# A change to a kernel

A Trainium2 kernel in Tile for eight cores. Each change is traced through the code before it is run; then its result is given, and at the end why.

## The inputs

From the reference program:

~~~python
D_MODEL = 2048
BATCH = 1
SEQ = 256
DEPTH = 1
CHUNK = 64
HEAD_DIM = 64
D_SSD = D_MODEL
D_RWKV = D_MODEL
D_MIX = D_SSD + D_RWKV
SSD_HEADS = D_SSD // HEAD_DIM
SSD_GROUPS = 4
SSD_HPG = SSD_HEADS // SSD_GROUPS
SSD_STATE = 128
CONV_WIDTH = 4
D_XBC = D_SSD + 2 * SSD_GROUPS * SSD_STATE
RWKV_HEADS = D_RWKV // HEAD_DIM
DECAY_LORA = 96
AAA_LORA = 96
GATE_LORA = 256
D_RWKV_IN = 3 * D_RWKV + DECAY_LORA + AAA_LORA + GATE_LORA
D_IN = D_SSD + D_XBC + SSD_HEADS + D_RWKV_IN
D_FF = -(-8 * D_MODEL // (3 * 256)) * 256
RMS_EPS = 1e-6
GATED_NORM_EPS = 1e-5
GN_EPS = 64e-5
kernel_name = "hymba_style_ssd_rwkv7_hybrid_block"
_first_inputs = setup_float32
_narrow_inputs = setup_float32
~~~

The reference program's inputs, by name, type and shape, before any split over the cores:

~~~text
x: bfloat16 [1, 256, 2048]
norm1_g: bfloat16 [1, 2048]
w_in: bfloat16 [1, 2048, 11744]
ssd_conv_w: bfloat16 [1, 4, 3072]
ssd_conv_b: bfloat16 [1, 3072]
ssd_dt_bias: bfloat16 [1, 32]
ssd_A_log: bfloat16 [1, 32]
ssd_D: bfloat16 [1, 32]
ssd_norm_g: bfloat16 [1, 2048]
rwkv_mu: bfloat16 [1, 6592]
rwkv_w0: bfloat16 [1, 2048]
rwkv_w2: bfloat16 [1, 96, 2048]
rwkv_a0: bfloat16 [1, 2048]
rwkv_a2: bfloat16 [1, 96, 2048]
rwkv_g2: bfloat16 [1, 256, 2048]
rwkv_k_k: bfloat16 [1, 2048]
rwkv_k_a: bfloat16 [1, 2048]
rwkv_r_k: bfloat16 [1, 2048]
rwkv_gn_w: bfloat16 [1, 2048]
rwkv_gn_b: bfloat16 [1, 2048]
w_out: bfloat16 [1, 4096, 2048]
norm2_g: bfloat16 [1, 2048]
w_gate: bfloat16 [1, 2048, 5632]
w_up: bfloat16 [1, 2048, 5632]
w_down: bfloat16 [1, 5632, 2048]
norm_f_g: bfloat16 [2048]
~~~

## The kernel

This version passes the check below. Parts that the changes do not touch are left out, as marked.

~~~python
import numpy as np
import ml_dtypes
import concourse.bass as bass
import concourse.tile as tile
from concourse import mybir
F32 = mybir.dt.float32
BF = mybir.dt.bfloat16
AF = mybir.ActivationFunctionType
OP = mybir.AluOpType
AX = mybir.AxisListType
GROUPS = [list(range(8))]
ALL8 = ("core_a", "core_b", "hbm")
D = 2048
O_Z, O_XS, O_B, O_C, O_DT = 0, 2048, 4096, 4608, 5120
O_R = 5152
O_K, O_V, O_L = O_R + 2048, O_R + 4096, O_R + 6144
DC = 0.6065306597126334
PR_G1, PR_MU, PR_MUL = 0, 8, 11
PR_W0, PR_A0, PR_KK, PR_KA, PR_RK, PR_CBX, PR_CWX, PR_CBB, PR_CWB, PR_SNG = 0, 1, 2, 3, 4, 5, 6, 10, 11, 15
def input_shard_spec():
    s8 = (None, ALL8)
    return {
        "ssd_dt_bias": s8, "ssd_A_log": s8, "ssd_D": s8, "ssd_norm_g": s8,
        "rwkv_w0": s8, "rwkv_a0": s8, "rwkv_k_k": s8, "rwkv_k_a": s8, "rwkv_r_k": s8,
        "rwkv_gn_w": s8, "rwkv_gn_b": s8,
        "rwkv_w2": (None, None, ALL8), "rwkv_a2": (None, None, ALL8), "rwkv_g2": (None, None, ALL8),
        "w_gate": (None, None, ALL8), "w_up": (None, None, ALL8), "w_down": (None, ALL8, None),
    }
def _consts():
    i = np.arange(128)
    cols, off = [], {}
    def add(name, a):
        off[name] = (sum(c.shape[1] for c in cols), a.shape[1])
        cols.append(a.astype(np.float32))
    s, t = i[:, None], i[None, :]
    add("ident", np.eye(128))
# ... lines 37 to 44 left out
    add("mask16", (s // 8) == np.arange(16)[None, :])
    for cg in range(8):
        e = np.zeros((128, 128))
        e[i, (i % 16) * 8 + cg] = 1.0
        add("E%d" % cg, e)
    add("cgsel", ((t % 8) == s) * 1.0)
    return np.concatenate(cols, axis=1).astype(ml_dtypes.bfloat16), off
def kernel(tc, ins, outs):
    nc = tc.nc
    out = outs[0]
    V, S, G, T, SP = nc.vector, nc.scalar, nc.gpsimd, nc.tensor, nc.sync
# ... lines 56 to 63 left out
    pm_dram = nc.inline_tensor(pm, name="kpair")
    from contextlib import ExitStack
    with ExitStack() as es:
        es.enter_context(nc.allow_non_contiguous_dma(reason="small parameter loads"))
# ... lines 68 to 74 left out
        def psA(name, shape=(128, 512), dt=F32):
            return pA.tile(list(shape), dt, name=name, tag="a")
        def psB(name, shape=(128, 512), dt=F32):
            return pB.tile(list(shape), dt, name=name, tag="b")
        def st(name, shape, dt=BF):
            return wp.tile(list(shape), dt, name=name)
        def st0(name, shape, dt=BF):
            return p0.tile(list(shape), dt, name=name)
        def stt(tag, name, shape, dt=BF, bufs=2):
            return wp.tile(list(shape), dt, name=name, tag=tag, bufs=bufs)
        def wtile(name, shape, off, dt=BF):
            return wt.tile(list(shape), dt, name=name, offset=off)
        O_WL, O_X, O_XT = 49152, 49152 + 2304, 49152 + 2304 + 8192
        O_LOR, O_CS = O_XT + 8192, O_XT + 12288
        def after(a, b):
            tc.add_manual_dep(a.ins, b.ins.name, mybir.DependencyInfo(mybir.DependencyClass.Sync, mybir.DependencyReason.DATA), reason="pace")
# ... lines 91 to 104 left out
        S.dma_start(out=cst[:, 0:130], in_=c_dram[:, 0:130])
        S.dma_start(out=prow[PR_G1:PR_G1 + 8, :], in_=ins["norm1_g"][0, :].rearrange("(r c) -> r c", c=256))
        def C(name):
            o, n = coff[name]
            return cst[:, o:o + n]
        ident = C("ident")
        pid = SP.partition_id()
        grp = pid // 2
        mu, cw, cb = ins["rwkv_mu"], ins["ssd_conv_w"], ins["ssd_conv_b"]
        SP.dma_start(out=prow[PR_MU:PR_MU + 3, :], in_=mu[0, 0:6144].rearrange("(j c) -> j c", j=3)[:, bass.ds(pid * 256, 256)])
        SP.dma_start(out=prow[PR_MUL:PR_MUL + 1, 0:64], in_=mu[0:1, bass.ds(pid * (-64) + 6528, 64)])
        w_in = ins["w_in"][0].rearrange("(k p) c -> p k c", p=128)
        wL = wtile("wL", [128, 16, 68], O_WL)
        SP.dma_start(out=wL[:, :, 0:64], in_=w_in[:, :, bass.ds(pid * (-64) + (O_L + 384), 64)])
        SP.dma_start(out=wL[:, :, 64:68], in_=w_in[:, :, bass.ds(pid * 4 + O_DT, 4)])
        wreg = {}
        def wload(name, base):
            t = wtile(name, [128, 16, 256], len(wreg) * 8192)
            wreg[name] = t
            ds = []
            for q in range(2):
                ds.append(SP.dma_start(out=t[:, q * 8:(q + 1) * 8, :], in_=w_in[:, q * 8:(q + 1) * 8, bass.ds(pid * 256 + base, 256)]))
            return t, ds
        wK, _ = wload("wK", O_K)
        wR, _ = wload("wR", O_R)
        G.dma_start(out=small[64:68, 0:1], in_=ins["ssd_dt_bias"][0, :].unsqueeze(1))
        G.dma_start(out=small[64:68, 1:2], in_=ins["ssd_A_log"][0, :].unsqueeze(1))
        for r, n in ((PR_W0, "rwkv_w0"), (PR_A0, "rwkv_a0"), (PR_KK, "rwkv_k_k"), (PR_KA, "rwkv_k_a"), (PR_RK, "rwkv_r_k")):
            G.dma_start(out=prow2[r:r + 1, :], in_=ins[n][:, :])
        w2p, a2p, g2p = st("w2p", [128, 2, 256]), st("a2p", [128, 2, 256]), st("g2p", [128, 4, 256])
        V.memset(w2p[:], 0.0)
        V.memset(a2p[:], 0.0)
        V.memset(g2p[64:128], 0.0)
        w2, a2_, g2 = ins["rwkv_w2"], ins["rwkv_a2"], ins["rwkv_g2"]
        SP.dma_start(out=w2p[0:32, 0, :], in_=w2[0, 64:96, :])
        SP.dma_start(out=w2p[0:64, 1, :], in_=w2[0, 0:64, :])
        SP.dma_start(out=a2p[0:64, 0, :], in_=a2_[0, 32:96, :])
        SP.dma_start(out=a2p[32:64, 1, :], in_=a2_[0, 0:32, :])
        wV, vd = wload("wV", O_V)
        SP.dma_start(out=prow3[PR_CBX:PR_CBX + 1, :], in_=cb[0:1, bass.ds(pid * 256, 256)])
        SP.dma_start(out=prow3[PR_CWX:PR_CWX + 4, :], in_=cw[0, :, bass.ds(pid * 256, 256)])
        SP.dma_start(out=prow3[PR_SNG:PR_SNG + 1, :], in_=ins["ssd_norm_g"][:, :])
        bco = grp * 128 + (pid % 2) * 512
        SP.dma_start(out=prow3[PR_CBB:PR_CBB + 1, 0:128], in_=cb[0:1, bass.ds(bco + 2048, 128)])
        SP.dma_start(out=prow3[PR_CWB:PR_CWB + 4, 0:128], in_=cw[0, :, bass.ds(bco + 2048, 128)])
        nh = st0("nh", [128, 8], F32)
        V.memset(nh[:], -0.5)
        def rsqrt(dst, src, scale, eps, n, behind=None):
            ts = V.tensor_scalar(dst, src, scale, eps, op0=OP.mult, op1=OP.add)
            if behind is not None:
                after(ts, behind)
            return G.tensor_tensor(dst, dst, nh[:, 0:n], op=OP.pow)
        junk = st0("junk", [128, 256])
        ss = st("ss", [128, 2, 2], F32)
        rs = st("rs", [128, 2], F32)
        sc = st("sc", [128, 2], F32)
        u = x_sb
        xj = xT[:].rearrange("p a b -> p (a b)")
        HD = D // 2
        S.activation(xj[:, 0:HD], x_sb[:, 0, 0:HD], AF.Square, accum_out=ss[:, 0, 0:1])
        V.tensor_tensor_reduce(out=xj[:, HD:D], in0=x_sb[:, 0, HD:], in1=x_sb[:, 0, HD:], scale=1.0, scalar=0.0,
                               op0=OP.mult, op1=OP.add, accum_out=ss[:, 0, 1:2])
        S.activation(xj[:, D:2 * D], x_sb[:, 1, :], AF.Square, accum_out=ss[:, 1, 0:1])
        V.tensor_tensor(sc[:, 0:1], ss[:, 0, 0:1], ss[:, 0, 1:2], op=OP.add)
        pow0 = rsqrt(rs[:, 0:1], sc[:, 0:1], 1.0 / D, 1e-6, 1)
        def gset(dst, val):
            after(G.memset(dst, val), pow0)
        pcp = psB("pcp", [128, 2, 32], BF)
        for i in range(2):
            T.transpose(pcp[:, i, :], prow[:, i * 128:(i + 1) * 128], ident[0:32, 0:32])
        pca = st("pca", [128, 2, 32], F32)
        V.tensor_copy(pca[:], pcp[:])
        pda = st("pda", [128, 2, 4], F32)
        V.tensor_scalar(pda[:], pca[:, :, PR_MU:PR_MU + 4], -1.0, 1.0, op0=OP.mult, op1=OP.add)
        for tt in range(2):
            tps = []
            for hf in range(2):
                us_ = u[:, tt, hf * HD:(hf + 1) * HD], x_sb[:, tt, hf * HD:(hf + 1) * HD]
                if tt and hf:
                    S.activation(*us_, AF.Copy, scale=rs[:, tt:tt + 1])
                else:
                    ul = V.tensor_scalar(*us_, rs[:, tt:tt + 1], None, op0=OP.mult)
                tp = psA("tp", [128, 8, 128], BF)
                for k in range(8):
                    T.transpose(tp[:, k, :], u[:, tt, (hf * 8 + k) * 128:(hf * 8 + k + 1) * 128], ident)
                tps.append(tp)
            if tt == 0:
                rsqrt(rs[:, 1:2], ss[:, 1, 0:1], 1.0 / D, 1e-6, 1, ul)
            for hf in range(2):
                tp = tps[hf]
                for q in range(2):
                    r0 = PR_G1 + hf * 4
                    na = 0 if q == 0 or tt == 0 else 4
                    for k in range(na):
                        S.activation(xT[:, hf * 8 + 1 + 2 * k, tt * 128:(tt + 1) * 128], tp[:, 1 + 2 * k, :], AF.Copy, scale=pca[:, 1, r0 + k:r0 + k + 1])
                    if na < 4:
                        b0 = q + 2 * na
                        V.tensor_tensor(
                            xT[:, hf * 8 + b0:hf * 8 + 8:2, tt * 128:(tt + 1) * 128], tp[:, b0:8:2, :],
                            pca[:, q, r0 + na:r0 + 4].unsqueeze(2).to_broadcast([128, 4 - na, 128]), op=OP.mult)
        def proj(ps, w, c0, m=128, ks=range(16)):
            for k in ks:
                T.matmul(ps[0:m, :], w[:, k, c0:c0 + m], xT[:, k, :], start=(k == 0), stop=(k == 15))
        def shift_gen(name, w, row, r, pss=None):
# ... lines 209 to 211 left out
            for i in range(2):
                if pss:
                    ps = pss[i]
                else:
                    ps = psA(name + "ps", [128, 256])
                    proj(ps, w, i * 128, ks=range(8))
                    yield
                    proj(ps, w, i * 128, ks=range(8, 16))
                S.activation(a[:, i, :], ps[:], AF.Copy, scale=pda[:, i, row:row + 1])
                V.tensor_scalar(b[:, i, 1:257], ps[:], pca[:, i, PR_MU + row:PR_MU + row + 1], None, op0=OP.mult)
                V.tensor_tensor(r[:, i, :], a[:, i, :], b[:, i, 0:256], op=OP.add)
                yield
        psL = psA("psL", [128, 256])
        psK = [psA("k0ps", [128, 256]) for _ in range(2)]
        lk = ((psL, wL, 0, 68), (psK[0], wK, 0, 128), (psK[1], wK, 128, 128))
        for tt, b in ((0, 0), (0, 1), (1, 0), (0, 2), (1, 1), (1, 2)):
            ps, w, c0, m = lk[b]
            cols = slice(tt * 128, tt * 128 + 128)
            for k in range(16):
                T.matmul(ps[0:m, cols], w[:, k, c0:c0 + m], xT[:, k, cols], start=(k == 0), stop=(k == 15))
        lb = st("lb", [64, 257])
        V.memset(lb[:, 0:1], 0.0)
# ... lines 234 to 245 left out
        for _ in shift_gen("k0", wK, 1, kk0, psK):
# ... lines 247 to 254 left out
        def P(i, r):
            return pc[:, i, r:r + 1]
        pcp = psB("pcp2", [128, 2, 32], BF)
        for i in range(2):
# ... lines 259 to 270 left out
        for tt in range(2):
            for i in range(2):
                T.matmul(pn[:, tt, 2 * i:2 * i + 2], ksq[:, i, tt * 128:(tt + 1) * 128], C("hsel"), start=True, stop=True)
        rn2 = st("rn2", [128, 2, 4], F32)
        V.tensor_scalar(rn2[:], pn[:], 1e-24, None, op0=OP.max)
# ... lines 276 to 281 left out
        late = []
        def ld(dst, src, paced=None):
            d = SP.dma_start(out=dst, in_=src)
            late.append(d)
            after(d, lo_done)
            return d
        wBC = wtile("wBC", [128, 16, 128], len(wreg) * 8192)
        wreg["wBC"] = wBC
        ld(wBC[:], w_in[:, :, bass.ds(bco + O_B, 128)])
        ld(g2p[0:64, :, :], g2[0].rearrange("(j r) c -> r j c", j=4))
        wX, _ = wload("wX", O_XS)
        c32 = st0("c32", [128, 384], F32)
        ld(c32[:], f_dram[:, :])
        def rowb(name, src):
            t = st(name, [128, 256])
            ld(t[:], src.partition_broadcast(128))
            return t
        gnw = rowb("gnw", ins["rwkv_gn_w"][0, :])
        gnb = rowb("gnb", ins["rwkv_gn_b"][0, :])
# ... lines 301 to 306 left out
        xo = st0("xo", [128, 2, 256])
        ld(xo[:], x[0].rearrange("(a t) c -> a t c", a=2)[:, bass.ds(pid * 16, 16), :].rearrange("a i (cg c) -> (i cg) a c", cg=8))
        nrow = st0("nrow", [128, 512])
        gset(nrow[:], 0.0)
# ... lines 311 to 314 left out
        big = list(zd)
        def ldb(dst, src):
            d = SP.dma_start(out=dst, in_=src)
            after(d, big[-2])
            big.append(d)
        wO = st0("wO", [128, 4, D])
        wg = ins["w_gate"][0].rearrange("(k p) c -> p k c", p=128)
        wu = ins["w_up"][0].rearrange("(k p) c -> p k c", p=128)
        wD = [st0("wD%d" % j, [128, D]) for j in range(4)]
        wGU = {}
        def load_gu(q, j, halves, dep=None):
            w = (wg, wu)[j]
            if q * 2 + j not in wGU:
                wGU[q * 2 + j] = wtile("wF%d%d" % (q, j), [128, 8, 704], (q * 2 + j) * 11264)
            t = wGU[q * 2 + j]
            for s in halves:
                ldb(t[:, s * 4:s * 4 + 4, :], w[:, q * 8 + s * 4:q * 8 + s * 4 + 4, :])
                if dep is not None:
                    after(big[-1], dep)
        def load_down(dep):
            wD.extend(wtile("wD%d" % j, [128, D], O_XT + (j - 4) * 4096) for j in (4, 5))
            after(G.memset(wD[5][64:128, :], 0.0), sent[0])
            for j in range(6):
                n = 128 if j < 5 else 64
                ldb(wD[j][0:n, :], ins["w_down"][0][j * 128:j * 128 + n, :])
                after(big[-1], dep)
        rr, vv = st("r0", [128, 2, 256]), st("v0", [128, 2, 256])
# ... lines 342 to 351 left out
        def diagonals(cwr, i, eng):
            for j in range(4):
                dgs[cwr, i, j] = dg = stt("cvd", "cvd%d%d%d" % (cwr, i, j), [128, 128], bufs=9)
                eng.tensor_scalar(dg[:], ident, P(i, cwr + j), None, op0=OP.mult)
# ... lines 356 to 371 left out
        def halves(t, i):
            return t[:, i, :].rearrange("p (b c) -> p b c", b=2)
        for i in range(2):
            for j in range(2):
                T.matmul(pw[:, i, :], w2p[:, j, i * 128:(i + 1) * 128], tw[:, j, :], start=(j == 0), stop=(j == 1))
            S.activation(thw[:, i, :], pw[:, i, :], AF.Tanh, scale=0.5, bias=pd[:, i, 4:5])
            V.tensor_scalar(thw[:, i, :], thw[:, i, :], 0.5, 0.5, op0=OP.mult, op1=OP.add)
            V.tensor_tensor_scan(cs[:, i].rearrange("p b c -> p (b c)"), rst[:, 0:2, :].rearrange("p a b -> p (a b)"),
                                 thw[:, i, :], 0.0, op0=OP.mult, op1=OP.add)
        for i in range(2):
            for j in range(2):
                T.matmul(pa[:, i, :], a2p[:, j, i * 128:(i + 1) * 128], ad[:, j, :], start=(j == 0), stop=(j == 1))
            S.activation(tha[:, i, :], pa[:, i, :], AF.Tanh, scale=0.5, bias=pd[:, i, 5:6])
        for i in range(2):
            S.activation(Wc[:, i, :, 2:130], cs[:, i], AF.Exp, scale=-DC)
            V.scalar_tensor_tensor(bh[:, i, :], tha[:, i, :], 1.0, kkr[:, i, :], op0=OP.add, op1=OP.mult)
            S.activation(Wi[:, i], cs[:, i], AF.Exp, scale=DC)
            for e in range(2):
                sl = slice(e * 64, e * 64 + 64)
                V.tensor_tensor(arz[sl, 2 * i + e, :, 0, :], halves(kkr, i)[sl], Wc[sl, i, :, 1:129], op=OP.mult)
            V.scalar_tensor_tensor(halves(bh, i), halves(bh, i), -0.5, Wi[:, i], op0=OP.mult, op1=OP.mult)
        dcol_i = S.activation(dcol[:], cs[:, :, 0, 127], AF.Exp, scale=-DC)
        next(gR)
        next(gR, None)
        for r, i in ((PR_CWB, 0), (PR_CWX, 0), (PR_CWX, 1)):
            diagonals(r, i, G)
        def c4(t):
            return t[:].rearrange("p a (b c) -> p a b c", b=2)
        rk = st("rk", [128, 2, 256])
        def prep():
            for i in range(2):
                S.activation(kp[:, i, :], tha[:, i, :], AF.Identity, scale=pd[:, i, 6:7], bias=pd[:, i, 7:8])
            V.tensor_tensor(kp[:], kp[:], kk0[:], op=OP.mult)
            V.tensor_tensor(c4(kh), c4(kp), Wi[:], op=OP.mult)
            for e in range(2):
                sl = slice(e * 64, e * 64 + 64)
                V.tensor_tensor(arz[sl, e::2, :, 1, :], c4(rr)[sl], Wc[sl, :, :, 2:130], op=OP.mult)
            G.tensor_tensor(ar[:, :, 1, 0, :], c4(kkr)[:, :, 1], Wc[:, :, 1, 1:129], op=OP.mult)
            G.tensor_tensor(ar[:, :, 1, 1, :], c4(rr)[:, :, 1], Wc[:, :, 1, 2:130], op=OP.mult)
            after(S.activation(sg[0:64], lor[:, 0:4, :], AF.Tanh, scale=0.5), dcol_i)
        def bc4(name):
            return C(name).unsqueeze(1).to_broadcast([128, 4, 128])
        def ev(eng, dst, src):
            if eng is S:
                S.activation(dst, src, AF.Copy)
            else:
                V.tensor_copy(dst, src)
        Ak, Rk, Rb, P2, P2T, Mo2 = {}, {}, {}, {}, {}, {}
        def score(name, c, src, ar_):
            ps = psB(name, [128, 4, 128])
            for h in range(4):
                T.matmul(ps[:, h, :], src[:, h // 2, c * 128:c * 128 + 128], arz[:, h, c, ar_, :], start=True, stop=True)
            return ps
        def mm4(name, l, r):
            ps = psB(name, [128, 4, 128])
            for h in range(4):
                T.matmul(ps[:, h, :], l[:, h, :], r[:, h, :], start=True, stop=True)
            return ps
        def sb4(name):
            return stt("ch", name, [128, 4, 128], bufs=15)
        def mask_scores(slow, c, dst, ps, mask, scaled=False):
            if slow:
                for h in range(4):
# ... lines 435 to 445 left out
        def flush(n):
            for _ in range(n):
                pend.pop(0)()
        def rk_score(c, masked):
            pr_ = score("sR", c, kh, 1)
            Rk[c] = wtile("Rk%d" % c, [128, 4, 128], O_X + 5120 + c * 2048)
            masked(Rk[c], pr_, "u")
        def rb_score(c, masked):
            pb_ = score("sB", c, bh, 1)
            Rb[c] = st("Rb%d" % c, [128, 4, 128])
            masked(Rb[c], pb_, "u", True)
        def fast_masked(*a):
            mask_scores(False, 0, *a)
        def slow_masked(*a):
            mask_scores(True, 1, *a)
        def chain(c):
            slow = c == 1
            def copy(eng, dst, src):
                if eng is S:
                    S.activation(dst, src, AF.Copy)
                else:
                    V.tensor_copy(dst, src)
            def masked(*a):
                mask_scores(slow, c, *a)
            def mm4add(name, l, r, q, dst, eng=V):
                ps = psB(name, [128, 4, 128])
                wide = slow and eng is S
                for h in range(4):
                    T.matmul(ps[:, h, :], l[:, h, :], r[:, h, :], start=True, stop=not wide)
                    if wide:
                        T.matmul(ps[:, h, :], ident, q[:, h, :] if q else ident, start=False, stop=True)
                if wide:
                    copy(eng, dst[:], ps[:])
                else:
                    V.tensor_tensor(dst[:], ps[:], q[:] if q else bc4("ident"), op=OP.add)
# ... lines 481 to 489 left out
            def pieces():
                for lv, b in enumerate((16, 32, 64)):
                    m = wtile("Mo%d_%d" % (c, lv), [128, 4, 128], O_WL + c * 1024) if lv == 0 else st("Mo%d_%d" % (c, lv), [128, 4, 128])
                    gset(m[:], 0.0)
                    for s0 in range(0, 128, 2 * b):
                        cp = G.tensor_copy(m[s0:s0 + b, :, s0 + b:s0 + 2 * b], Mf[s0:s0 + b, :, s0 + b:s0 + 2 * b])
                        if slow:
                            after(cp, srs_done[0])
                    Mo.append(m)
# ... lines 499 to 532 left out
            PT = sb4("PT0_%d" % c)
# ... lines 534 to 539 left out
            for lv in range(2):
                z = mm4("z1", Mo[lv], PT)
                ZT = sb4("ZT%d_%d" % (lv, c))
                copy(S, ZT[:], z[:])
                yield
                if lv == 0:
                    PTn = sb4("PT%d_%d" % (lv + 1, c))
                    mm4add("z3", Pc, ZT, PT, PTn)
                    PT = PTn
# ... lines 549 to 552 left out
            P2[c] = Pc
        def tokmajor(name, src, tt, scale=None):
            tp = psA(name + "p", [128, 4, 64], BF)
            for i in range(2):
                T.transpose(tp[:, 2 * i:2 * i + 2, :], src[:, i, tt * 128:(tt + 1) * 128], ident)
            d = st(name, [128, 4, 64])
            if scale is None:
                S.activation(d[:], tp[:], AF.Copy)
            else:
                V.tensor_tensor(d[:], tp[:], scale.unsqueeze(2).to_broadcast([128, 4, 64]), op=OP.mult)
            return d
# ... lines 564 to 590 left out
        def gates():
            for tt in range(2):
                g_sb = gsb[tt]
                a1, a2 = st("a1_%d" % tt, [128, 256]), st("a2_%d" % tt, [128, 4, 64])
                after(G.tensor_tensor(a1[:], g_sb[:], gnw[:], op=OP.mult), conv_done[0])
                after(G.tensor_tensor(a2[:], vt[tt][:], bon[:, tt, :].unsqueeze(2).to_broadcast([128, 4, 64]), op=OP.mult), conv_done[0])
                a2f = a2[:].rearrange("p a b -> p (a b)")
                G.tensor_tensor(a2f, a2f, gnb[:], op=OP.add)
                G.tensor_tensor(a2f, a2f, g_sb[:], op=OP.mult)
                A1[tt], A2[tt] = a1, a2
# ... lines 601 to 604 left out
        def conv_proj(name, w, i, cwr, box):
            ps = psA(name + "ps", [128, 256])
            proj(ps, w, i * 128, ks=range(8))
            yield
            proj(ps, w, i * 128, ks=range(8, 16))
            e = stt("cve", name + "_e", [128, 260])
            V.memset(e[:, 0:4], 0.0)
            S.activation(e[:, 4:260], ps[:], AF.Copy)
            box.append((name, i, e, cwr))
            yield
        conv_done = []
        def conv_silu(box, hc, res):
            name, i, e, cwr = box.pop(0)
            pcv = psA(name + "cv", [128, 256])
            for j in range(4):
                T.matmul(pcv[:], dgs[cwr, i, j][:], e[:, 1 + j:257 + j], start=(j == 0), stop=(j == 3))
            th, hx = stt("cvt", name + "_t", [128, 256]), stt("cvh", name + "_h", [128, 256])
            S.activation(th[:], pcv[:], AF.Tanh, scale=0.5, bias=hcb[:, i, hc:hc + 1])
            S.activation(hx[:], pcv[:], AF.Identity, scale=0.5, bias=hcb[:, i, hc:hc + 1])
            yield
            o = st(name, [128, 256])
            conv_done[:] = [V.scalar_tensor_tensor(o[:], th[:], 1.0, hx[:], op0=OP.add, op1=OP.mult)]
            res.append(o)
# ... lines 628 to 646 left out
        def dt_columns():
            for tt in range(2):
                tp = psA("dtp", [128, 128])
                T.transpose(tp[:], dtt[:, tt * 128:(tt + 1) * 128], c32[:, 0:128])
                V.tensor_copy(dcl[:, tt, 0, :], tp[:, 64:68])
                V.tensor_scalar(dcl[:, tt, 1, :], tp[:, 96:100], -1.0, None, op0=OP.mult)
        def ssd():
            box = []
            yield from conv_proj("BC", wBC, 0, PR_CWB, box)
            bc = []
            xg = conv_proj("xs0", wX, 0, PR_CWX, box)
            next(xg)
            yield
            yield from conv_silu(box, 1, bc)
            mine = bc[0]
            bcr = wtile("bcr", [128, 8, 256], O_CS)
# ... lines 663 to 666 left out
            BC = wtile("BC2", [128, 2, 256], O_LOR)
# ... lines 668 to 672 left out
            yield
            yield from xg
            yield from conv_proj("xs1", wX, 1, PR_CWX, box)
            xs = []
            yield from conv_silu(box, 0, xs)
            yield
            yield from conv_silu(box, 0, xs)
            Dd = [st("Dd%d" % i, [128, 128]) for i in range(2)]
            for h in range(4):
# ... lines 682 to 686 left out
            def decay(tt, hs):
                n = 256 - tt * 128
                if tt not in Ms:
                    Ms[tt] = st("ssm%d" % tt, [128, 4, n])
                for h in hs:
                    ps = psA("lps", [128, n])
                    T.matmul(ps[:], C("sel%d" % h), dta[:, tt * 128:256], start=True, stop=False)
                    T.matmul(ps[:, 0:128], ident, C("neg"), start=False, stop=True)
                    S.activation(Ms[tt][:, h, :], ps[:], AF.Exp, bias=dcl[:, tt, 1, h:h + 1])
            def x_tile(tt):
                tp = psA("xtp", [128, 4, 64], BF)
                for i in range(2):
                    T.transpose(tp[:, 2 * i:2 * i + 2, :], xs[i][:, tt * 128:(tt + 1) * 128], ident)
                Xd[tt] = st("xd%d" % tt, [128, 4, 64])
                V.tensor_tensor(Xd[tt][:], tp[:], dcl[:, tt, 0, :].unsqueeze(2).to_broadcast([128, 4, 64]), op=OP.mult)
            def cb():
                for tt in range(2):
                    n = 256 - tt * 128
                    ps = psA("cbp", [128, n])
                    T.matmul(ps[:], Bc[:, tt * 128:(tt + 1) * 128], Cc[:, tt * 128:256], start=True, stop=True)
                    CB[tt] = st("cb%d" % tt, [128, n])
                    V.tensor_copy(CB[tt][:], ps[:])
            def mask(tt):
                n = 256 - tt * 128
                V.tensor_tensor(Ms[tt][:], Ms[tt][:], CB[tt][:].unsqueeze(1).to_broadcast([128, 4, n]), op=OP.mult)
            def z_tile(tt):
                ps = psA("zps", [128, 256])
                for k in range(16):
                    T.matmul(ps[:], xT[:, k, tt * 128:(tt + 1) * 128], wZ[:, k, :], start=(k == 0), stop=(k == 15))
                    if k == 7:
                        yield
                th, hz = stt("cvt", "zt%d" % tt, [128, 256]), stt("cvh", "zh%d" % tt, [128, 256])
                S.activation(th[:], ps[:], AF.Tanh, scale=0.5)
                S.activation(hz[:], ps[:], AF.Copy, scale=0.5)
                yield
                V.scalar_tensor_tensor(zz[:, tt, :], th[:], 1.0, hz[:], op0=OP.add, op1=OP.mult)
            def y_tile(lt):
                ps = psA("yps", [128, 4, 64])
                for i in range(2):
                    T.matmul(ps[:, 2 * i:2 * i + 2, :], xs[i][:, lt * 128:(lt + 1) * 128], Dd[i][:], start=True, stop=False)
                    for h in (2 * i, 2 * i + 1):
                        for tt in range(lt + 1):
                            o = (lt - tt) * 128
                            T.matmul(ps[:, h, :], Ms[tt][:, h, o:o + 128], Xd[tt][:, h, :], start=False, stop=(tt == lt and h == 2 * i + 1))
                yield
                V.tensor_tensor(yz[:, lt, :], ps[:].rearrange("p a b -> p (a b)"), zz[:, lt, :], op=OP.mult)
# ... lines 733 to 762 left out
            yield
            yield from z_tile(0)
            yield from y_tile(0)
            yield
            def tile1():
# ... lines 768 to 777 left out
                yield
                yield from y_tile(1)
                yield
            tails.extend((y_scale(0), tile1(), y_scale(1)))
            yield
        tails = []
        srs_done = []
        def to_yT(k0, src, tt):
            tp = psB("ytp", [128, 2, 128], BF)
            for i in range(2):
                T.transpose(tp[:, i, :], src[:, i * 128:(i + 1) * 128], ident)
            S.activation(yT[:, k0:k0 + 2, tt * 128:(tt + 1) * 128], tp[:], AF.Copy)
        def ssd_out(tt):
            tp = psB("ytp", [128, 2, 128], BF)
            for i in range(2):
                T.transpose(tp[:, i, :], yz[:, tt, i * 128:(i + 1) * 128], ident)
            for i in range(2):
                S.activation(yT[:, i, tt * 128:(tt + 1) * 128], tp[:, i, :], AF.Copy, scale=P(i, PR_SNG))
        Sb = st("Sb", [128, 2, 128])
        def mm4n(ps, l, r, start=True, stop=True):
            for h in range(4):
                T.matmul(ps[:, h, :], l[:, h, :], r[:, h, :], start=start, stop=stop)
        def chunk_out(c):
            ps = psB("rhs", [128, 4, 64])
            for i in range(2):
                if c:
                    T.matmul(ps[:, 2 * i:2 * i + 2, :], ar[:, i, c, 0, :], Sb[:, i, :], start=True, stop=False)
                for h in (2 * i, 2 * i + 1):
                    T.matmul(ps[:, h, :], Ak[c][:, h, :], vt[c][:, h, :], start=(c == 0), stop=(c == 0 or h == 2 * i + 1))
            rh = st("rh%d" % c, [128, 4, 64])
            S.activation(rh[:], ps[:], AF.Copy)
            yield
            w = st("w%d" % c, [128, 4, 64])
            ps = psB("wps", [128, 4, 64])
            mm4n(ps, P2[c], rh)
            if c:
                S.activation(w[:], ps[:], AF.Copy)
            else:
                V.tensor_copy(w[:], ps[:])
            yield
# ... lines 818 to 820 left out
            if c:
                S.activation(x_[:], ps[:], AF.Copy)
            else:
                V.tensor_copy(x_[:], ps[:])
            yield
# ... lines 826 to 831 left out
            for i in range(2):
                if c:
                    T.matmul(py[:, 2 * i:2 * i + 2, :], ar[:, i, c, 1, :], Sb[:, i, :], start=True, stop=False)
                for h in (2 * i, 2 * i + 1):
                    T.matmul(py[:, h, :], Rk[c][:, h, :], vt[c][:, h, :], start=(c == 0), stop=False)
                    T.matmul(py[:, h, :], Rb[c][:, h, :], us[:, h, :], start=False, stop=(c == 0 or h == 2 * i + 1))
            yield
            mean = st("mean%d" % c, [128, 4], F32)
            var = st("var%d" % c, [128, 4], F32)
            yc = st("yc%d" % c, [128, 4, 64])
            y2 = rh
            V.tensor_reduce(mean[:], py[:], axis=AX.X, op=OP.add)
            V.scalar_tensor_tensor(yc[:], mean[:].unsqueeze(2).to_broadcast([128, 4, 64]), -1.0 / 64, py[:], op0=OP.mult, op1=OP.add)
            V.tensor_tensor(y2[:], yc[:], yc[:], op=OP.mult)
            V.tensor_reduce(var[:], y2[:], axis=AX.X, op=OP.add)
            rsqrt(var[:], var[:], 1.0 / 64, 64e-5, 4)
            V.tensor_tensor(yc[:], yc[:], A1[c][:].rearrange("p (a b) -> p a b", a=4), op=OP.mult)
            yield
            if c == 0:
                pS = psB("pS", [128, 2, 128])
                for i in range(2):
                    hs = slice(2 * i, 2 * i + 2)
                    T.matmul(pS[:, i, :], kt[0][:, hs, :], vt[0][:, hs, :], start=True, stop=False)
                    T.matmul(pS[:, i, :], bt[0][:, hs, :], us[:, hs, :], start=False, stop=True)
            yield
            yo = w[:].rearrange("p a b -> p (a b)")
            V.tensor_tensor(yc[:], yc[:], var[:].unsqueeze(2).to_broadcast([128, 4, 64]), op=OP.mult)
            V.tensor_tensor(w[:], yc[:], A2[c][:], op=OP.add)
            if c == 0:
                yield
            to_yT(2, yo, c)
            yield
            if c == 0:
                for i in range(2):
                    V.scalar_tensor_tensor(Sb[:, i, :], pS[:, i, :], dcol[:, i:i + 1], C("bd64"), op0=OP.mult, op1=OP.mult)
            yield
        def run(*gens):
            for _ in gens[0]:
                for g in gens[1:]:
                    next(g, None)
        def drain(*gens):
            gens = list(gens)
            while gens:
                for g in list(gens):
                    if next(g, gens) is gens:
                        gens.remove(g)
        hres = st0("hres", [128, 2, 256], F32)
        def evac(dst, src, j):
            if j % 2:
                S.activation(dst, src, AF.Copy)
            else:
                V.tensor_copy(dst, src)
        def scatter(tag, piece, part, rec):
            j = n = 0
            for q, rc in enumerate(rec):
                w = rc[:].shape[-1]
                for _ in range(w // 512):
                    piece(j, part[:, j * 512:(j + 1) * 512])
                    j += 1
                    yield
                with tc.collective(replica_groups=GROUPS, shared_outs=[rc[:]], sems=1, stream="rs%s%d" % (tag, q)) as cc:
                    (sem,) = cc.sems
                    inc = cc.remote_dma_broadcast_einops(rc[:], part[:, n:n + w], remote_sem=sem, rearrange="R (S a) f -> S (R a) f")
                    cc.wait_inc(sem, inc, acquire=[rc[:]])
                n += w
            yield
        def row_sum(rec, res):
            ps = psB("rps", [128, 256])
            res.append(ps)
            cg = 0
            for q, rc in enumerate(rec):
                if q:
                    yield
                for o in range(0, rc[:].shape[-1], 256):
                    T.matmul(ps[:], C("E%d" % cg), rc[:, o:o + 256], start=(cg == 0), stop=(cg == 7))
                    cg += 1
        def norm(tag, h, gain, v):
            q = st0("q" + tag, [128, 1], F32)
            S.activation(junk[:, 0:256], h, AF.Square, accum_out=q[:])
            yield
            ps = psB("nps", [128, 1])
            T.matmul(ps[:], c32[:, 128:256], q[:], start=True, stop=True)
            r = st0("r" + tag, [128, 1], F32)
            rsqrt(r[:], ps[:], 1.0, 1e-6, 1)
            yield
            V.scalar_tensor_tensor(v[:], h, r[:], gain, op0=OP.mult, op1=OP.mult)
            yield
        early = {}
        def outproj(a, pss=None):
            def piece(j, dst):
                ps = pss[j] if pss else early[j] if j in early else psB("ops", [128, 512])
                if a:
                    for k in (2, 3) if j in early else (0, 1, 2, 3):
                        outmm(a, ps, j, k)
                if j == 3:
                    V.tensor_copy(dst[:, 0:256], ps[:, 0:256])
                    S.activation(dst[:, 256:512], ps[:, 256:512], AF.Copy)
                else:
                    evac(dst, ps[:], j)
            return piece
        def outmm(a, ps, j, k):
            T.matmul(ps[:], yT[:, k, a * 128:(a + 1) * 128], wO[:, k, j * 512:(j + 1) * 512], start=(k == 2 - 2 * a), stop=(k == 1 + 2 * a))
        vT, rBs = {}, {}
        sent = []
        def ex(a, part, rec, ev_, pss=None):
            yield from scatter("o%d" % a, outproj(a, pss), part, rec)
            if a == 0:
                pT = psA("pT", [128, 2, 8, 16])
                for j in range(2):
                    T.matmul(pT[:, j].rearrange("p c i -> p i c"), xo[:, a, j * 128:(j + 1) * 128], ident, start=(j == 0), stop=False)
            if a == 0:
                for cg in range(8):
                    rc, o = (rec[0], cg * 256) if cg < 4 else (rec[1 + (cg - 4) // 2], cg % 2 * 256)
                    for j in range(2):
                        T.matmul(pT[:, j, cg, :], rc[:, o + j * 128:o + j * 128 + 128], C("E0")[:, 0::8], start=False, stop=(cg == 7 and j == 1))
                    if cg == 3:
                        yield
                src = pT[:]
            else:
                res = []
                yield from row_sum(rec, res)
                hb = st("hb%d" % a, [128, 256])
                V.tensor_tensor(hb[:], res[0][:], xo[:, a, :], op=OP.add)
                yield
                tp = psB("vtp", [128, 2, 128], BF)
                for j in range(2):
                    T.transpose(tp[:, j, :], hb[:, j * 128:(j + 1) * 128], ident)
                src = tp[:].rearrange("p j (i c) -> p j c i", c=8)
            mine = st("vm%d" % a, [128, 8, 2, 16])
            sent.append(V.tensor_tensor(mine[:].rearrange("p c j i -> p j c i"), src, gT[:].unsqueeze(3).to_broadcast([128, 2, 8, 16]), op=OP.mult))
            with tc.collective(replica_groups=GROUPS, shared_outs=[ev_[:]], sems=1, stream="ag%d" % a) as cc:
                (sem,) = cc.sems
# ... lines 964 to 967 left out
            if a == 0:
                res = []
                for _ in row_sum(rec, res):
                    pass
            hr = V.tensor_tensor(hres[:, a, :], res[0][:], xo[:, a, :], op=OP.add)
            if a == 0:
                load_gu(1, 1, (1,), hr)
            q, r = st0("qn%d" % a, [128, 1], F32), st0("rn%d" % a, [128, 1], F32)
            S.activation(junk[:, 0:256], hres[:, a, :], AF.Square, accum_out=q[:])
            yield
            ps = psB("nps", [128, 1])
            T.matmul(ps[:], c32[:, 128:256], q[:], start=True, stop=True)
            rsqrt(r[:], ps[:], 1.0, 1e-6, 1)
            yield
# ... lines 982 to 985 left out
            ps = psB("rbp", [128, 16])
            T.matmul(ps[:], c32[:, 256:384], rd[:], start=True, stop=True)
            V.tensor_copy(rrow[:], ps[:])
            rB = st0("rB%d" % a, [128, 8, 16], F32)
            with tc.collective(replica_groups=GROUPS, shared_outs=[rB[:]], sems=1, stream="rb%d" % a) as cc:
                (sem,) = cc.sems
                inc = cc.remote_dma_broadcast_einops(rB[:], rrow[:], remote_sem=sem, repeat="R p f -> S p R f")
                cc.wait_inc(sem, inc, acquire=[rB[:]])
            rBs[a] = rB[:].rearrange("p r i -> p (r i)")
            yield
        got_rB = []
        def ffn(a, act):
            e = vT[a][:].rearrange("p r (k i) -> p r k i", i=16)
            V.memset(act[64:128, 5, :], 0.0)
            def gu(ps, which, j):
                for k in range(16):
                    T.matmul(ps[:], wGU[(k // 8) * 2 + which][:, k % 8, j * 128:(j + 1) * 128], e[:, :, k, :], start=(k == 0), stop=(k == 15))
            def evac_gu(j, pg, pu):
                rB = rBs[a]
                gr, gs = (p0.tile([128, 128], dt, name="%s%d_%d" % (t, a, j), tag=t, bufs=2) for t, dt in (("gr", F32), ("gs", BF)))
                got_rB.append(V.tensor_tensor(gr[:], pg[:], rB, op=OP.mult))
                S.activation(gs[:], gr[:], AF.Silu)
                ur = p0.tile([128, 128], F32, name="ur%d_%d" % (a, j), tag="ur", bufs=2)
                V.tensor_tensor(ur[:], pu[:], rB, op=OP.mult)
                V.tensor_tensor(act[:, j, :], gs[:], ur[:], op=OP.mult)
            prev = None
            for j in range(5):
                pg = psA("fg", [128, 128])
                gu(pg, 0, j)
                yield
                pu = psA("fu", [128, 128])
                gu(pu, 1, j)
                yield
                if prev:
                    evac_gu(*prev)
                    yield
                prev = (j, pg, pu)
            pg = psA("fg", [128, 128])
            for k in range(16):
                T.matmul(pg[:], wE[:, k, :], e[:, :, k, :], start=(k == 0), stop=(k == 15))
            yield
            evac_gu(*prev)
            rB = rBs[a]
            gr, gs, us_ = (p0.tile([n, 128], dt, name="%s%d_5" % (t, a), tag=t, bufs=2) for t, dt, n in (("gr", F32, 128), ("gs", BF, 64), ("ur", F32, 64)))
            V.tensor_tensor(gr[:], pg[:], rB, op=OP.mult)
            S.activation(gs[:], gr[0:64, :], AF.Silu)
            V.tensor_copy(us_[:], gr[64:128, :])
            V.tensor_tensor(act[0:64, 5, :], gs[:], us_[:], op=OP.mult)
            yield
        def down(a, act, part, rec):
            def piece(j, dst):
                ps = psA("dps", [128, 512])
                for k in range(6):
                    T.matmul(ps[:], act[:, k, :], wD[k][:, j * 512:(j + 1) * 512], start=(k == 0), stop=(k == 5))
                if j == 3:
                    V.tensor_copy(dst[:, 0:256], ps[:, 0:256])
                    S.activation(dst[:, 256:512], ps[:, 256:512], AF.Copy)
                else:
                    evac(dst, ps[:], j)
            res = []
            yield from scatter("d%d" % a, piece, part, rec)
            yield from row_sum(rec, res)
            hf = st("hf%d" % a, [128, 256], F32)
            V.tensor_tensor(hf[:], res[0][:], hres[:, a, :], op=OP.add)
            o = out[0, a * 128:(a + 1) * 128, :].rearrange("(r i) (cg c) -> (i cg) r c", i=16, cg=8)
            fin = st("fin%d" % a, [128, 8, 256])
            y = st("y%d" % a, [128, 256])
            def gather(dst, src, tag):
                with tc.collective(replica_groups=GROUPS, shared_outs=[dst], sems=1, stream=tag) as cc:
                    (sem,) = cc.sems
                    inc = cc.remote_dma_broadcast_einops(dst, src, remote_sem=sem, repeat="R p f -> S p R f")
                    cc.wait_inc(sem, inc, acquire=[dst])
            if a == 0:
                yield from norm("f%d" % a, hf[:], nf, y)
                gather(fin[:], y[:], "fin")
                yield
                SP.dma_start(out=o[0:64], in_=fin[0:64])
                SP.dma_start(out=o[64:128], in_=fin[64:128])
                return
            q, r = st("qf", [128, 1], F32), st("rf", [128, 1], F32)
            S.activation(junk[:, 0:256], hf[:], AF.Square, accum_out=q[:])
            V.tensor_tensor(y[:], hf[:], nf, op=OP.mult)
            gather(fin[:], y[:], "fin1")
            ps = psB("nps", [128, 1])
            T.matmul(ps[:], c32[:, 128:256], q[:], start=True, stop=True)
            rsqrt(r[:], ps[:], 1.0, 1e-6, 1)
            rall = st("rall", [128, 8, 1], F32)
            gather(rall[:], r[:], "rfin")
            fo = st("fo", [128, 8, 256])
            for eng, a0, n, q in ((V, 0, 2, SP), (S, 6, 2, S), (V, 2, 2, SP), (V, 4, 2, SP)):
                for i in range(a0, a0 + n):
                    if eng is S:
                        S.activation(fo[:, i, :], fin[:, i, :], AF.Copy, scale=rall[:, i, :])
                    else:
                        eng.tensor_scalar(fo[:, i, :], fin[:, i, :], rall[:, i, :], None, op0=OP.mult)
                q.dma_start(out=o[:, a0:a0 + n], in_=fo[:, a0:a0 + n])
        f, side, c0, c1 = ssd(), rwkv_side(), chain(0), chain(1)
        next(gV)
        next(gV)
        next(c0)
        prep()
        softplus()
        next(gV)
        next(gV, None)
        next(f)
        next(f)
        es.enter_context(tc.manual_schedule(engines={mybir.EngineType.PE, mybir.EngineType.DVE, mybir.EngineType.Activation}))
        def step(g, n=1):
            for _ in range(n):
                next(g, None)
        o0, o1 = chunk_out(0), chunk_out(1)
        gT = st0("gT", [128, 2, 8])
        def gains():
            pn2 = psB("pn2", [128, 512])
            T.matmul(pn2[:], C("cgsel"), nrow[:], start=True, stop=True)
            S.activation(n2f[:], pn2[:], AF.Copy)
            tp = psB("gtp", [128, 2, 8], BF)
            for j in range(2):
                T.transpose(tp[:, j, :], nrow[0:8, j * 128:(j + 1) * 128], ident[0:8, 0:8])
            V.tensor_copy(gT[:], tp[:])
# ... lines 1106 to 1162 left out
        step(c1)
        pss = [psA("ops", [128, 512]) for _ in range(4)]
        def outs_half(js, ks):
            for j in js:
                for k in ks:
                    outmm(0, pss[j], j, k)
# ... lines 1169 to 1171 left out
        part0 = wtile("part0", [128, D], 45056)
        rec0 = [wtile("rec0_%d" % q, [128, w], O_LOR + o * 2) for q, (o, w) in enumerate(((0, 1024), (1024, 512), (1536, 512)))]
        ev0 = wtile("ev0", [128, 8, 256], O_CS)
        e0 = ex(0, part0, rec0, ev0, pss)
# ... lines 1176 to 1222 left out
        step(f0, 3)
        def early_out(j):
            early[j] = psB("ops", [128, 512])
            for k in (0, 1):
                outmm(1, early[j], j, k)
        early_out(0)
        step(o1, 2)
        early_out(1)
        early_out(2)
        drain(o1)
        drain(f0)
        mix_pool.__exit__(None, None, None)
        wp = es.enter_context(tc.sbuf_pool(name="late", bufs=1, reuse_waits="tile"))
        ev1 = st("ev1", [128, 8, 256])
        e1 = ex(1, st("parto1", [128, D]), [st("reco1_%d" % q, [128, w]) for q, w in enumerate((1024, 512, 512))], ev1)
        act1 = st("act1", [128, 6, 128])
        step(e1, 4)
        for _ in f0:
            pass
        step(e1)
        d0 = down(0, act0, st("partd0", [128, D]), [st("recd0", [128, D])])
        step(d0)
        step(e1, 3)
        step(d0)
        step(e1)
        step(e1)
        step(d0)
        step(e1, 2)
        step(d0)
        f1 = ffn(1, act1)
        step(f1)
        step(e1)
        step(f1)
        step(d0)
        step(f1, 4)
        step(d0)
        step(f1, 3)
        step(d0)
        step(f1)
        step(f1)
        step(d0)
        step(f1, 3)
        step(d0)
        drain(f1)
        drain(d0)
        drain(down(1, act1, st("partd1", [128, D]), [st("recd1_%d" % q, [128, w]) for q, w in enumerate((1024, 512, 512))]))
~~~

## The check

Each version is built for the chip and then run in the instruction-level simulator with its race detector on. The run must end, and the outputs must be finite and agree with the reference within bounds. A version can fail by a data race, a semaphore race, a deadlock, NaN or inf, wrong values, a read of memory that it has not written, or a refusal by the build. The simulator fills memory that was never written with NaN and refuses most reads of bytes that still belong to an earlier tile. Tile gives a tile its slot at its first write; tiles of one tag take their slots in the order in which the code first writes them, while other ready work may be reordered; a deadlock over slots is found when the kernel is built.

## Change 1, to the kernel above

~~~diff
--- before.py
+++ after.py
@@ -150,6 +150,8 @@
         nh = st0("nh", [128, 8], F32)
         V.memset(nh[:], -0.5)
         def rsqrt(dst, src, scale, eps, n, behind=None):
+            if scale == 1.0:
+                return G.tensor_scalar(dst, src, eps, -0.5, op0=OP.add, op1=OP.pow)
             ts = V.tensor_scalar(dst, src, scale, eps, op0=OP.mult, op1=OP.add)
             if behind is not None:
                 after(ts, behind)
~~~

### Trace

1. The diff has one hunk, inside `rsqrt`. When `scale == 1.0` it returns early with one GpSimd instruction, `G.tensor_scalar(dst, src, eps, -0.5, op0=OP.add, op1=OP.pow)`. On that path the Vector `tensor_scalar`, the `behind` edge and the `G.tensor_tensor` against `nh` are not issued. Touched buffers are `dst` and `src` of each caller with scale 1.0. No pool tag, semaphore, shape or index is edited.

2. Which calls take the branch? The test is on a Python float at trace time. `rsqrt(rs[:, 0:1], sc[:, 0:1], 1.0 / D, 1e-6, 1)` gives 1/2048, and so does the call on `rs[:, 1:2]` with `behind=ul`. `rsqrt(var[:], var[:], 1.0 / 64, 64e-5, 4)` gives 1/64. These three keep the old path, so `pow0` and the `ul` edge are unchanged. The printed calls with exactly 1.0 are in `norm` (`rsqrt(r[:], ps[:], 1.0, 1e-6, 1)`), in `ex` (the same operands) and in `down` for a == 1 (the same again). Left-out lines may hold other calls; they are not needed here.

3. Is the arithmetic the same? The old path computes src * 1.0 + eps and raises it to `nh`, which `V.memset(nh[:], -0.5)` fills. The new path computes (src + eps) ** -0.5. The two forms agree, `[128, 1]` goes to `[128, 1]`, and the scalars are immediates. Values close as a concern. None of the three callers passes `behind`, so no ordering edge is lost either.

4. Where does `src` live in those three calls? In `ex` the lines are `ps = psB("nps", [128, 1])`, then `T.matmul(ps[:], c32[:, 128:256], q[:], start=True, stop=True)`, then the `rsqrt`. The opening of `pB` is among the left-out lines, yet the matmul settles its memory: the Trainium skill's PSUM page states that TensorE has no SBUF write port and that its only output path is PSUM. A matmul destination is therefore PSUM, and `ps` is a PSUM tile of tag "b".

5. Which engine read that tile before, and which reads it now? Before, `V.tensor_scalar(dst, src, scale, eps, ...)` on VectorE read PSUM and wrote `dst`, an fp32 SBUF tile from `st0` or `st`. The following `G.tensor_tensor(dst, dst, nh[:, 0:n], op=OP.pow)` saw SBUF operands only: `dst` twice and `nh`. The Vector instruction was thus also the evacuation out of PSUM. In the new path `G` is `nc.gpsimd`, and its input is `ps[:]` directly.

6. Is a PSUM input legal for GpSimd? The PSUM page says GpSimd can neither read nor write PSUM, and that any GpSimd operation with a PSUM operand fails the compiler back end's verifier ("GPSIMD Instructions cannot access PSUM"). The engine is named explicitly as `G`, not `nc.any`, so no engine choice can route the instruction to VectorE. The operand is illegal for its engine.

7. Is the illegal call really traced? For a == 0, `ex` is created as `e0`; its stepping is in left-out lines. For a == 1 the printed schedule steps `e1` many times after `step(e1, 4)`. Independently, the last line drains `down(1, ...)`, whose body runs straight through `rsqrt(r[:], ps[:], 1.0, 1e-6, 1)` after `gather(fin[:], y[:], "fin1")`; `down(0, ...)` goes through `norm` as well and is drained. Both `down` generators reach the instruction with no runtime condition around it.

8. Remaining places, briefly. `nh` still has its users with 1/D and 1/64, so it is written and read as before. The slot of "nps" would now be released by the GpSimd reader instead of VectorE; Tile tracks that dependency on either engine. The consumers of `r` are unchanged: `norm` and `down` read or gather it after the GpSimd write, as they did when the `pow` was on GpSimd. Nothing here would fail earlier than the operand fault.

9. Weighing: values, shapes and ordering hold, while the three scale-1.0 calls each hand a matmul's PSUM output to GpSimd. That is certain on every schedule and is met while the kernel is built, before any simulated race or value could show. The forecast is a refusal by the build for a GpSimd operand in PSUM.

Verdict before the run: the build refuses it (chance of passing: 3 in 100).

### Result

The version was refused by the build.

~~~text
AssertionError: tensor_scalar on nc.gpsimd: op0=add and op1=pow must each be one of bypass, add, subtract, mult, max, min, is_equal, is_gt, is_ge, is_le, is_lt, the Pool engine's TENSOR_SCALAR op set (neuron-cc: NCC_IXCG966 "Instruction engine check failed (Pool)"; a bit-vector op pair is a Vector-engine-only form there, NCC_IBIR766). not_equal and the bit-vector ops run on nc.vector.tensor_scalar; divide, pow, mod and abs_max on neither engine's tensor_scalar
~~~

## Why change 1 failed

Another version passed the same check. Against the failing version (the hunks that bear on the fault; 4 others are left out):

~~~diff
--- before.py
+++ after.py
@@ -150,8 +150,6 @@
         nh = st0("nh", [128, 8], F32)
         V.memset(nh[:], -0.5)
         def rsqrt(dst, src, scale, eps, n, behind=None):
-            if scale == 1.0:
-                return G.tensor_scalar(dst, src, eps, -0.5, op0=OP.add, op1=OP.pow)
             ts = V.tensor_scalar(dst, src, scale, eps, op0=OP.mult, op1=OP.add)
             if behind is not None:
                 after(ts, behind)
~~~

The message names the operation pair, not the operand's memory. The added line `return G.tensor_scalar(dst, src, eps, -0.5, op0=OP.add, op1=OP.pow)` asks GpSimd for a TENSOR_SCALAR whose second operation is `pow`. By the assertion, each operation must be in the Pool engine's set: bypass, add, subtract, mult, max, min and five comparisons. `add` is in it and `pow` is not, so the builder asserts when such a call is traced. The message adds that `pow` runs on neither engine's `tensor_scalar`, so moving the same form to VectorE would not do.

The deciding rule comes from the message. The passing kernel raises to the power with another instruction, `G.tensor_tensor(dst, dst, nh[:, 0:n], op=OP.pow)`, whose exponent is a tensor that `V.memset(nh[:], -0.5)` fills; the `V.tensor_scalar` in `rsqrt` carries only `mult` and `add`.

Hunk 1 of the repair deletes the two added lines, so the scale-1.0 calls return to that pair. That is a cure: the refused instruction is gone.

A second fault stood in the same line: `src` is `ps[:]`, a matmul output in PSUM, which the PSUM page bars GpSimd from reading. No run shows it separately; the passing version evacuates it with `V.tensor_scalar`, so it lacks that fault too.

On a chip. The build refuses this version, so no program exists and nothing reaches a chip.

The trace in hindsight. The outcome was reached by a different cause: the build stopped on `pow`, not on the PSUM operand. Steps 4 to 6 decided the forecast, and the PSUM page supports their finding, but the message never mentions it. Step 3 checked arithmetic and shapes and said "Values close as a concern" without asking whether `tensor_scalar` on GpSimd offers `pow`. Step 8 is false where it says "Nothing here would fail earlier than the operand fault": the assertion reported was the operation check. Step 9 likewise closes on "a refusal by the build for a GpSimd operand in PSUM", where the refusal was for `op1=pow`. Which call was traced first stays open, since the stepping of `e0` is left out.

To carry over. When a change fuses two instructions into one on another engine, check each operation against that instruction's own set on that engine, since `pow` in `tensor_tensor` does not imply `pow` in `tensor_scalar`, and check whether a removed instruction was also the PSUM evacuation.
